# A change to a kernel

A Trainium2 kernel in Tile. Each change is traced through the code before it is run; then its result is given, and at the end why.

## The inputs

From the reference program:

~~~python
D_MODEL = 1024
BATCH = 1
SEQ = 256
DEPTH = 2
POOL_WINDOWS = (2, 4, 8, 16)
POOL_GROUPS = len(POOL_WINDOWS)
POOL_GROUP_DIM = D_MODEL // POOL_GROUPS
POOL_WIDTH = POOL_GROUPS * POOL_GROUP_DIM
ATTN_GROUPS = ((128, 1), (512, 4), (2048, 16))
HEADS_PER_GROUP = 4
N_HEADS = HEADS_PER_GROUP * len(ATTN_GROUPS)
HEAD_DIM = D_MODEL // 8
ATTN_WIDTH = N_HEADS * HEAD_DIM
ATTN_OUT = HEADS_PER_GROUP * HEAD_DIM
Q_BLOCK = 64
NEG_INF = -1e30
N_BUCKETS = 32
MAX_DISTANCE = 1024
D_FF = ((8 * D_MODEL // 3 + 255) // 256) * 256
CONV_WIDTH = 3
EPS = 1e-6
SPLITS = [int(s) for s in np.cumsum([POOL_WIDTH, ATTN_WIDTH, ATTN_WIDTH, ATTN_WIDTH, D_MODEL])]
IN_WIDTH = POOL_WIDTH + 3 * ATTN_WIDTH + 2 * D_MODEL
kernel_name = "hybrid_pool_dilated_attn_convffn_encoder"
_drawn_inputs = setup_inputs
def setup_inputs(seed: int = 0) -> dict:
    key = jax.random.key(seed)
    ks = jax.random.split(key, 16)
    f32 = jnp.float32
    def nrm(k, shape, scale):
        return jax.random.normal(k, shape, f32) * scale
    return {
        "x": nrm(ks[0], (BATCH, SEQ, D_MODEL), 1.0),
        "w_in": nrm(ks[1], (DEPTH, D_MODEL, IN_WIDTH), D_MODEL ** -0.5),
        "w_pool": nrm(ks[2], (DEPTH, POOL_GROUPS, POOL_GROUP_DIM, POOL_GROUP_DIM), POOL_GROUP_DIM ** -0.5),
        "pool_scale": 1.0 + nrm(ks[3], (DEPTH, POOL_WIDTH), 0.02),
        "w_a": nrm(ks[4], (DEPTH, POOL_WIDTH, D_MODEL), POOL_WIDTH ** -0.5),
        "w_b": nrm(ks[5], (DEPTH, ATTN_OUT, D_MODEL), ATTN_OUT ** -0.5),
        "w_o": nrm(ks[6], (DEPTH, D_MODEL, D_MODEL), D_MODEL ** -0.5),
        "norm1": 1.0 + nrm(ks[7], (DEPTH, D_MODEL), 0.02),
        "norm2": 1.0 + nrm(ks[8], (DEPTH, D_MODEL), 0.02),
        "w_up": nrm(ks[9], (DEPTH, D_MODEL, 2 * D_FF), D_MODEL ** -0.5),
        "conv_w": nrm(ks[10], (DEPTH, CONV_WIDTH, D_FF), CONV_WIDTH ** -0.5),
        "conv_b": nrm(ks[11], (DEPTH, D_FF), 0.01),
        "w_down": nrm(ks[12], (DEPTH, D_FF, D_MODEL), D_FF ** -0.5),
        "rel_bias": nrm(ks[13], (N_BUCKETS, N_HEADS), 0.2),
        "norm_f": 1.0 + nrm(ks[14], (D_MODEL,), 0.02),
    }
def setup_inputs(seed=0):
    import zlib
    import numpy as np
    out = dict(_drawn_inputs(seed))
    spreads = {}
    factors = {'pool_scale': 4.464,
     'norm1': 3.899,
     'norm2': 2.82,
     'conv_b': 8.0,
     'rel_bias': 3.55,
     'norm_f': 2.887}
    for name, (base, spread) in spreads.items():
        noise = np.random.default_rng([zlib.crc32(name.encode()), seed]).standard_normal(out[name].shape)
        drawn = base * np.exp(spread * noise) if base else spread * noise
        out[name] = __import__('jax').numpy.asarray(drawn.astype(out[name].dtype))
    for name, factor in factors.items():
        out[name] = (out[name] * factor).astype(out[name].dtype)
    return out
~~~

## The kernel

This version passes the check below. Parts that the changes do not touch are left out, as marked.

~~~python
from contextlib import ExitStack
import numpy as np
import concourse.bass as bass
import concourse.tile as tile
from concourse import mybir
from concourse._compat import with_exitstack
from concourse.masks import make_identity
F32 = mybir.dt.float32
F32R = mybir.dt.float32r
AF = mybir.ActivationFunctionType
ALU = mybir.AluOpType
AX = mybir.AxisListType
P = 128
D = 1024
S = 256
DEPTH = 2
KD = D // P
HD = 128
HPG = 4
NG = 3
NH = HPG * NG
AW = NH * HD
DFF = 2816
NF = DFF // P
EPS = 1e-6
NEG = -(2.0**100)
WINDOWS = (2, 4, 8, 16)
PAD = 8
C_Q, C_K, C_V, C_GP, C_GA = 1024, 1024 + AW, 1024 + 2 * AW, 1024 + 3 * AW, 2048 + 3 * AW
NT = 5
WARM = (5, 1, 2, 1)
PAIRS = (2, 4, 0, 1, 3, 5)
LAG = 6
ENTRY = 4
HALVES = (slice(0, 512), slice(512, D))
SEGMENTS = (HALVES, (slice(0, 512), slice(512, 768), slice(768, D)))
def _buckets(rel):
    n = -rel
    ret = (n < 0).astype(np.int32) * 16
    n = np.abs(n)
    large = 8 + (np.log(np.maximum(n, 1) / 8) / np.log(1024 / 8) * 8).astype(np.int32)
    large = np.minimum(large, 15)
    return (ret + np.where(n < 8, n, large)).astype(np.int32)
# ... lines 44 to 56 left out
def _edge_table():
    rows = []
    for w in WINDOWS:
        h = w // 2
        left = [w / (i + h) for i in range(h)]
        right = [w / (S - i + h) for i in range(S - h + 1, S)]
        rows.append(left + right + [1.0] * (16 - w + 1))
    return np.asarray(rows, np.float32).reshape(1, 64)
class Weights:
    RAW, BUFS, LOOK = 3, 5, 3
    def __init__(self, tc, pool, idle):
        self.tc, self.nc, self.pool, self.idle = tc, tc.nc, pool, idle
        self.loads, self.pieces = [], []
        self.n_loaded, self.n_split, self.n_got = 0, 0, 0
        self.raw, self.split = {}, {}
        self.live = set()
        self.behind, self.n_behind = (), 0
        self.n_scaled, self.gains = 0, None
    def add(self, src, shape, cuts, tag=None):
        n = len(self.loads)
        self.loads.append((src, shape, tag))
        return [(n, cut, c_shape) for cut, c_shape in cuts]
    def use(self, pieces, slots=()):
        slots = list(slots) + [None] * len(pieces)
        self.pieces += [p + (slot,) for p, slot in zip(pieces, slots)]
    def load(self, upto):
        while self.n_loaded < min(upto, len(self.loads)):
            src, shape, tag = self.loads[self.n_loaded]
            name = f"raw{self.n_loaded}"
            if tag is None:
                t = self.pool.tile([P, *shape], F32, tag="raw", bufs=self.RAW, name=name)
            else:
                t = self.idle.tile([P, *shape], F32, tag=tag, name=name)
            self.nc.sync.dma_start(out=t, in_=src)
            self.raw[self.n_loaded] = t
            self.n_loaded += 1
    def load_by(self, n):
        src, shape, tag = self.loads[self.n_loaded]
        t = self.pool.tile([P, *shape], F32, tag="raw", bufs=self.RAW, name=f"raw{self.n_loaded}")
        self.raw[self.n_loaded] = t
        self.n_loaded += 1
        step = shape[0] // n
        for c in range(0, shape[0], step):
            self.nc.sync.dma_start(out=t[:, c : c + step], in_=src[:, c : c + step])
            yield
    def queue_behind(self, insts, n):
        self.behind, self.n_behind = insts, self.n_split + n
    def _split(self, upto):
        nc = self.nc
        first = self.n_split
# ... lines 107 to 122 left out
    def open_next(self):
        nc, i = self.nc, self.n_split
        n, cut, shape, slot = self.pieces[i]
        if slot is None:
            self.live.add(i)
            h, l = (
                self.pool.tile([P, *shape], F32R, tag=tag, bufs=self.BUFS, name=f"{tag}{i}")
                for tag in ("wh", "wl")
            )
        else:
            tag, part, of = (*slot, 0, 1)[:3]
            if part == 0:
                self.shared = self.idle.tile([P, of, 2, *shape], F32R, tag=tag, name=f"{tag}{i}")
# ... lines 136 to 144 left out
        def scaled(j):
            k = (i * shape[0] + j) % KD
            g = self.gains[:, k : k + 1]
            return (
                lambda: nc.scalar.activation(h[:, j], src[:, j], AF.Copy, scale=g),
                lambda: nc.vector.scalar_tensor_tensor(
                    out=l[:, j], in0=src[:, j], scalar=g, in1=h[:, j].bitcast(F32),
                    op0=ALU.mult, op1=ALU.subtract,
                ),
            )
        return [scaled(j) for j in range(shape[0])]
    def get(self, look=LOOK):
        i = self.n_got
        self.n_got += 1
        self._split(i + 1 + look)
        return i, self.split[i]
    def free(self, i):
        self.live.discard(i)
@with_exitstack
def encoder(ctx, tc, x, w_in, w_pool, pool_scale, w_a, w_b, w_o, norm1, norm2, w_up, conv_w,
            conv_b, w_down, rel_bias, norm_f, onehot, edges, out):
    nc = tc.nc
    const = ctx.enter_context(tc.tile_pool(name="const", bufs=1))
    wpool = ctx.enter_context(tc.tile_pool(name="weights", bufs=1))
    big = ctx.enter_context(tc.tile_pool(name="big", bufs=1))
    sm = ctx.enter_context(tc.tile_pool(name="small", bufs=2))
    acc = ctx.enter_context(tc.tile_pool(name="acc", bufs=4, space=bass.MemoryType.PSUM))
    mmp = ctx.enter_context(tc.tile_pool(name="mmp", bufs=4, space=bass.MemoryType.PSUM))
    dram = ctx.enter_context(tc.tile_pool(name="dram", bufs=1, space=bass.MemoryType.DRAM))
    W = Weights(tc, wpool, big)
    def cols(w, c0):
        src = w[:, c0 : c0 + 256].rearrange("(k p) c -> p k c", p=P)
        return W.add(
            src, (8, 256), [((lambda t, j=j: t[:, :, j * P : (j + 1) * P]), (8, P)) for j in (0, 1)]
        )
    def rows(w, r0, n=2, c0=0, width=1024, tag=None, pieces=2):
        src = w[r0 : r0 + n * P, c0 : c0 + width].rearrange("(k p) c -> p k c", p=P)
        h = n // pieces
        return W.add(
            src, (n, width), [((lambda t, j=j: t[:, j * h : (j + 1) * h, :]), (h, width)) for j in range(pieces)],
            tag,
        )
    for l in range(DEPTH):
        for g in range(NG):
            c0 = C_V + g * 512
            slots = (("m2", 0, 2), ("m2", 1, 2), ("ybig",), ("at2",)) if g == 0 else ()
            for j in range(2):
                tag = "k1" if l == 0 and g == 1 and j == 0 else None
                W.use(rows(w_in[l], j * 512, 4, c0, 512, tag), slots[2 * j : 2 * j + 2])
        if l == 0:
            W.n_scaled = len(W.pieces)
        for c in range(3, -1, -1):
            W.use(cols(w_in[l], c * 256))
# ... lines 198 to 221 left out
        for c in range(4):
            W.use(rows(w_o[l], c * 256))
        slots = (("v1",), ("ybig",), ("at2",))
        for j in range(2):
            W.use(rows(w_up[l], j * 512, 4, 0, 512), slots[2 * j : 2 * j + 2])
        for f in range(0, NF, 2):
            a = cols(w_up[l], f * P) if f >= ENTRY else []
            g = cols(w_up[l], DFF + f * P)
            W.use([a[0], g[0], a[1], g[1]] if a else g)
            if f >= LAG:
                W.use(rows(w_down[l], (f - LAG) * P))
        for f in range(NF - LAG, NF, 2):
            W.use(rows(w_down[l], f * P))
    h = const.tile([P, 2, D], F32, name="h")
    xv = x[0].rearrange("(m t) d -> m t d", t=2)
    def gain(src):
        g = sm.tile([P, D], F32, tag="gain", bufs=1, name="gain")
        nc.sync.dma_start(out=g, in_=src.partition_broadcast(P))
        return g
    ident = const.tile([P, P], F32, name="ident")
    mhalf = const.tile([P, 1], F32, name="mhalf")
    gcol = const.tile([P, KD], F32, name="gcol")
    def begin():
        rows8 = sm.tile([KD, P], F32, tag="gain", bufs=1, name="grows")
        nc.scalar.dma_start(out=rows8, in_=norm1[0].rearrange("(k p) -> k p", p=P))
        first, second = W.load_by(4), W.load_by(2)
        def part_of_x(t, n):
            nc.sync.dma_start(out=h[:, t, HALVES[n]], in_=xv[:, t, HALVES[n]])
        part_of_x(0, 0)
        next(first)
        part_of_x(1, 0)
        for _ in range(3):
            next(first)
        part_of_x(0, 1)
        part_of_x(1, 1)
# ... lines 257 to 259 left out
        ones = sm.tile([P, P], F32, tag="s", name="ones")
        nc.vector.memset(ones, 1.0)
        make_identity(nc, ident)
        nc.vector.memset(mhalf, -0.5)
        ps = mmp.tile([P, P], F32, tag="mm", name="gain_ps")
        warm(ps, ones, WARM[0])
        nc.tensor.transpose(ps[:, 0:KD], rows8, ident[:KD, :KD])
        nc.vector.tensor_copy(gcol, ps[:, 0:KD])
        ps = mmp.tile([P, P], F32, tag="mm", name="warm_ps")
        warm(ps, ones, WARM[1])
        return lambda n: warm(ps, ones, n)
    def warm(ps, a, n):
        for _ in range(n):
            nc.tensor.matmul(ps, a, a, start=True, stop=True)
    prm = const.tile([P, DEPTH, 96], F32, name="prm")
    hps = const.tile([P, DEPTH, 8], F32, name="hps")
    edge = const.tile([P, 4, 16], F32, name="edge")
    def load_params():
        nc.sync.dma_start(out=edge.rearrange("p a b -> p (a b)"), in_=edges[0].partition_broadcast(P))
        for l in range(DEPTH):
            rowst = sm.tile([96, P], F32, tag="s", name="prow")
            nc.sync.dma_start(out=rowst[0:66, :], in_=conv_w[l].rearrange("w (f p) -> (w f) p", p=P))
            nc.sync.dma_start(out=rowst[66:88, :], in_=conv_b[l].rearrange("(f p) -> f p", p=P))
            nc.sync.dma_start(out=rowst[88:96, :], in_=pool_scale[l].rearrange("(f p) -> f p", p=P))
            pt = mmp.tile([P, 512], F32, tag="mm", name="prm_ps")
            nc.tensor.transpose(pt[:, :96], rowst, ident[:96, :96])
            nc.vector.tensor_copy(prm[:, l, :], pt[:, :96])
            nc.vector.tensor_scalar_mul(hps[:, l, :], prm[:, l, 88:96], 0.5)
    bt = const.tile([P, HPG, NT * P], F32, name="bt")
    def load_bias():
        oh = big.tile([P, NT * 256], F32, tag="ybig", name="onehot_sb")
        nc.gpsimd.memset(oh, 0.0)
        rb = sm.tile([P, P], F32, tag="s", name="rb")
        nc.gpsimd.memset(rb, 0.0)
        for r in (0, 64):
            nc.sync.dma_start(out=oh[r : r + 33, :], in_=onehot)
            for g in range(NG):
                cc = slice(32 * g, 32 * g + HPG)
                nc.sync.dma_start(out=rb[r : r + 32, cc], in_=rel_bias[:, g * HPG : (g + 1) * HPG])
        for g in range(NG):
            nc.gpsimd.memset(rb[32:33, 32 * g : 32 * g + HPG], 1.0)
        rr = sm.tile([P, P], F32R, tag="ms", name="rr")
        nc.vector.tensor_copy(rr, rb)
        nc.vector.tensor_sub(
            out=rr[64:96], in0=rb[64:96], in1=rr[64:96].bitcast(F32)
        )
        ohr = big.tile([P, NT * 256], F32R, tag="m2", name="onehot_r")
        nc.scalar.copy(out=ohr, in_=oh)
        return rr, ohr
    def build_bias(rr, ohr):
        fsb = big.tile([96, NT * 256], F32, tag="q1", name="fsb")
        for c0, groups in ((0, (0, 0)), (512, (0, 1)), (1024, (2,))):
            width = 256 * len(groups)
            ps = acc.tile([P, 512], F32, tag="acc", name="f_ps")
            nc.tensor.matmul(ps[:, :width], rr, ohr[:, c0 : c0 + width], start=True, stop=True)
            for j, g in enumerate(groups):
                cc = slice(j * 256, (j + 1) * 256)
                rows = slice(32 * g, 32 * g + HPG)
                nc.vector.tensor_copy(fsb[rows, c0 + j * 256 : c0 + (j + 1) * 256], ps[rows, cc])
            yield
        n = HPG * NT * 256
        fd = dram.tile([1, n], F32, name="fd")
        fv = fd[0].rearrange("(h e) -> h e", h=HPG)
        for g, cc in enumerate((slice(0, 768), slice(768, 1024), slice(1024, 1280))):
            nc.sync.dma_start(out=fv[:, cc], in_=fsb[32 * g : 32 * g + HPG, cc])
        sk = dram.tile([P, n + 1], F32, name="sk")
        nc.sync.dma_start(out=sk[:, 0:n], in_=fd[0].partition_broadcast(P))
        for blk, kind in enumerate((2, 0, 1, 3, 4)):
            src = bass.AP(
                sk.tensor, sk.offset + kind * 256 + 127, [[n, P], [NT * 256, HPG], [1, P]]
            )
            nc.sync.dma_start(out=bt[:, :, blk * P : (blk + 1) * P], in_=src)
        yield
    def bias_of(t, hh):
        if t == 0:
            return bt[:, hh, P:].rearrange("p (a b) -> p a b", a=2)
        b = bt[:, hh, 0:256]
        (pstep, pn), _ = b.ap
        return bass.AP(b.tensor, b.offset, [[pstep, pn], [3 * P, 2], [1, 256]])
    class Norm:
        def __init__(self, fin, ahead=None):
            self.fin, self.ahead = fin, ahead
            self.xn = big.tile([P, 2, D], F32, tag="xn", name="xn")
            self.ss = [sm.tile([P, 4], F32, tag="ss", name="ss") for _ in range(2)]
        def add(self, t, n, cc, ps=None):
            ss = self.ss[t]
            if ps is not None:
                nc.vector.tensor_add(out=h[:, t, cc], in0=ps, in1=h[:, t, cc])
            junk = sm.tile([P, 512], F32, tag="s", name="junk")
            nc.scalar.activation(
                junk[:, 0 : cc.stop - cc.start], h[:, t, cc], AF.Square, scale=D**-0.5,
                accum_out=ss[:, n : n + 1],
            )
            if self.ahead is not None:
                nc.vector.tensor_mul(out=self.xn[:, t, cc], in0=h[:, t, cc], in1=self.ahead[:, cc])
            if n == 0:
                nc.gpsimd.tensor_scalar_add(ss[:, 3:4], ss[:, 0:1], EPS)
            else:
                nc.gpsimd.tensor_add(out=ss[:, 3:4], in0=ss[:, 3:4], in1=ss[:, n : n + 1])
            if cc.stop == D:
                r = sm.tile([P, 1], F32, tag="rstd", name="rstd")
# ... lines 361 to 363 left out
    def to_channels(x2, psum, g):
        tag = "acc" if psum is acc else "mm"
        def fin(t, r, xn):
            for n in range(4):
                cc = slice(n * 256, (n + 1) * 256)
                nc.vector.scalar_tensor_tensor(
                    out=xn[:, cc], in0=h[:, t, cc], scalar=r[:, 0:1], in1=g[:, cc],
                    op0=ALU.mult, op1=ALU.mult,
                )
            for n in range(2):
                pt = psum.tile([P, 4, P], F32, tag=tag, name="xt_ps")
                ks = slice(4 * n, 4 * n + 4)
                for k in range(4):
                    c0 = (4 * n + k) * P
                    nc.tensor.transpose(pt[:, k, :], xn[:, c0 : c0 + P], ident)
                oh, ol = (x2[:, ks, part, t, :] for part in (0, 1))
                last = [
                    nc.scalar.copy(out=oh, in_=pt),
                    nc.vector.tensor_sub(out=ol, in0=pt, in1=oh.bitcast(F32)),
                ]
                if n == 0:
                    yield
            if t == 1:
                W.queue_behind(last, 6)
        return fin
    def store(t, r, xn):
        ov = out[0].rearrange("(m t) d -> m t d", t=2)
        nc.vector.tensor_scalar_mul(xn[:, 0:512], xn[:, 0:512], r[:, 0:1])
        nc.sync.dma_start(out=ov[:, t, 0:512], in_=xn[:, 0:512])
        nc.scalar.mul(out=xn[:, 512:], in_=xn[:, 512:], mul=r[:, 0:1])
        nc.sync.dma_start(out=ov[:, t, 512:], in_=xn[:, 512:])
        yield
    def chunk_mm(ps, wh, wl, xh, xl, nk):
        for k in range(nk):
            nc.tensor.matmul(ps, wh(k), xh[:, k], start=(k == 0), stop=False)
            nc.tensor.matmul(ps, wh(k), xl[:, k], start=False, stop=False)
            nc.tensor.matmul(ps, wl(k), xh[:, k], start=False, stop=(k == nk - 1))
    def two_sums(ps, wh, wl, x2, nk):
        for k in range(nk):
            nc.tensor.matmul(ps, wh(k), x2[:, k], start=(k == 0), stop=False)
        for k in range(nk):
            nc.tensor.matmul(ps[:, 1], wl(k), x2[:, k, 0], start=False, stop=(k == nk - 1))
    def proj(x2):
        i, (wh, wl) = W.get()
        ps = mmp.tile([P, 2, S], F32, tag="mm", name="proj_ps")
        two_sums(ps, lambda k: wh[:, k, :], lambda k: wl[:, k, :], x2, KD)
        W.free(i)
        return ps[:, 0], ps[:, 1]
    def halves(a):
        return a.rearrange("p (t m) -> p t m", t=2)
    def in_order(a):
        return a.rearrange("p (m t) -> p t m", t=2)
    def add_up(out, sums):
        nc.scalar.copy(out=out, in_=sums[1])
        nc.vector.tensor_add(out=out, in0=sums[0], in1=out)
    def row_mm(ps, ah, al, wh, wl, first, last):
        nc.tensor.matmul(ps, ah, wh, start=first, stop=False)
        nc.tensor.matmul(ps, ah, wl, start=False, stop=False)
        nc.tensor.matmul(ps, al, wh, start=False, stop=last)
    def residual_mm(parts, n, done, hold=4, fill=None):
        ps = [[acc.tile([P, 512], F32, tag="acc", name="res_ps") for _ in range(2)] for _ in range(2)]
        def one(part, ps_, t, cc, start, stop):
            ah, al, wh, wl = part
            row_mm(ps_, ah[:, t], al[:, t], wh[:, 0, cc], wl[:, 0, cc], start, stop)
        held = []
        for k in range(n):
# ... lines 430 to 432 left out
            if k < n - hold:
                for t in range(2):
                    for c in range(2):
                        one(part, ps[t][c], t, slice(c * 512, c * 512 + 512), k == 0, False)
                W.free(i)
            else:
                held.append((i, part))
            yield
        then, half = None, None
        for t in range(2):
            for m, cc in enumerate(SEGMENTS[t]):
                c, c0 = divmod(cc.start, 512)
                res = ps[t][c][:, c0 : c0 + cc.stop - cc.start]
                if c0:
                    nc.vector.tensor_add(out=h[:, t, cc], in0=res, in1=h[:, t, cc])
                    res = mmp.tile([P, cc.stop - cc.start], F32, tag="mm", name="res2_ps")
                for j, (i, part) in enumerate(held):
                    one(part, res, t, cc, c0 != 0 and j == 0, j == hold - 1)
                if half:
                    run(half)
                    half = None
                if then and m:
                    half = then()
                    next(half)
                    then = None
                then = done(t, m, cc, res) or then
        if half:
            run(half)
        rest = fill() if fill else None
        half = then()
        next(half)
# ... lines 464 to 468 left out
    def run(gen):
        for _ in gen:
            pass
    def v_tile():
        return acc.tile([P, 512], F32, tag="acc", name="v_ps")
    def v_sum(ps, x2, t, n, piece):
        _, (wh, wl) = piece
        passes = [(0, wh, 0), (0, wl, 0), (1, wh, 0), (0, wh, 1), (0, wl, 1), (1, wh, 1)]
        for m, (part, w, j) in enumerate(passes):
            nc.tensor.matmul(
                ps, x2[:, 2 * n + j, part, t, :], w[:, j, :], start=(n + m == 0),
                stop=(n == 3 and m == 5),
            )
    def two_parts(tag, name):
        return big.tile([P, KD, 2, 2, P], F32R, tag=tag, name=name)
    def begin_values_of_x():
        more = begin()
        W.gains = gcol
        raw_x = [
            big.tile([P, KD, 2, P], F32R, tag=tag, name=name) for tag, name in (("xn", "xuh"), ("q1", "xul"))
        ]
        xuh, xul = raw_x
        ss = [sm.tile([P, 4], F32, tag="ss", name="ss") for _ in range(2)]
        rs = [sm.tile([P, 1], F32, tag="rstd", name="rstd") for _ in range(2)]
        def turn_x(t, c0, n=4):
            ks = slice(c0, c0 + n)
            pt = mmp.tile([P, n, P], F32, tag="mm", name="xt_ps")
            for k in range(n):
                nc.tensor.transpose(pt[:, k, :], h[:, t, (c0 + k) * P : (c0 + k + 1) * P], ident)
            def keep():
                nc.scalar.copy(out=xuh[:, ks, t, :], in_=pt)
                nc.vector.tensor_sub(out=xul[:, ks, t, :], in0=pt, in1=xuh[:, ks, t, :].bitcast(F32))
            return keep
        def square(t, n):
            cc = HALVES[n]
            junk = sm.tile([P, 512], F32, tag="p", bufs=3, name="junk")
            if n == 0:
                nc.scalar.activation(
                    junk, h[:, t, cc], AF.Square, scale=D**-0.5, accum_out=ss[t][:, n : n + 1]
                )
            else:
                nc.vector.scalar_tensor_tensor(
                    out=junk, in0=h[:, t, cc], scalar=1.0 / D, in1=h[:, t, cc],
                    op0=ALU.mult, op1=ALU.mult, accum_out=ss[t][:, n : n + 1],
                )
            if n == 0:
                nc.gpsimd.tensor_scalar_add(ss[t][:, 3:4], ss[t][:, 0:1], EPS)
            else:
                nc.gpsimd.tensor_add(out=ss[t][:, 3:4], in0=ss[t][:, 3:4], in1=ss[t][:, 1:2])
                return nc.gpsimd.tensor_tensor(out=rs[t], in0=ss[t][:, 3:4], in1=mhalf, op=ALU.pow)
        def whole(n, tag):
            ks = slice(4 * n, 4 * n + 4)
            f = big.tile([P, 4, 2, P], F32, tag=tag, name="xu")
            nc.vector.tensor_add(out=f, in0=xuh[:, ks].bitcast(F32), in1=xul[:, ks].bitcast(F32))
            return f
        ps = [v_tile() for _ in range(2)]
        chunks, pieces = {}, []
        def split(k):
            if k % 2 == 0:
                pieces.append(W.n_split)
                chunks[k], chunks[k + 1] = W.open_next()
            return chunks[k]
        def product(t, k, kind):
            wh, wl = W.split[pieces[k // 2]]
            a, w = {"hh": (xuh, wh), "lh": (xul, wh), "hl": (xuh, wl)}[kind]
            first = k == 0 and kind == "hh"
            last = k == KD - 1 and kind == ("lh" if t else "hl")
            return nc.tensor.matmul(ps[t], a[:, k, t, :], w[:, k % 2, :], start=first, stop=last)
        def both(k):
            hi, lo = split(k)
            hi()
            return lo()
        def products(*steps):
            for t, k, kinds in steps:
                for kind in kinds:
                    last = product(t, k, kind)
            return last
        keep = turn_x(0, 0, 2), turn_x(0, 2, 2)
        more(WARM[2])
        keep[0]()
        both(0)
        keep[1]()
        products((0, 0, ("hh", "lh")))
        keep = turn_x(1, 0)
        products((0, 0, ("hl",)))
        more(WARM[3])
        keep()
        both(1)
        products((1, 0, ("hh", "hl", "lh")), *((t, 1, ("hh", "lh", "hl")) for t in range(2)))
        both(2)
        products(*((t, 2, ("hh", "lh", "hl")) for t in range(2)))
        keep = turn_x(0, 4)
        both(3)
# ... lines 562 to 565 left out
        keep()
        products((0, 3, ("hh", "lh", "hl")))
        keep = turn_x(1, 4)
        both(4)
        keep()
        W.load(5)
        products((1, 3, ("hh", "lh", "hl")), (0, 4, ("hh", "lh", "hl")))
        both(5)
        pool = square(1, 1)
        products((1, 4, ("hh", "lh", "hl")), (0, 5, ("hh", "lh", "hl")))
        for k in range(6, KD):
            both(k)
            products((1, k - 1, ("hh", "lh", "hl")), (0, k, ("hh", "lh", "hl")))
        f1 = whole(1, "k0")
        pe = products((1, KD - 1, ("hh", "hl", "lh")))
        W.load(6)
        W.n_got = W.n_split
# ... lines 583 to 587 left out
    def first_values(rs, raw_x, fs, done, pe, keep_values):
        xuh, xul = raw_x
        x2 = two_parts("x", "x2")
        rows = mmp.tile([P, 2, P], F32, tag="mm", name="r_ps")
        with tc.issue_after(pe.ins):
            for t in range(2):
                nc.tensor.transpose(rows[:, t, :], rs[t][:, 0:1].to_broadcast([P, P]), ident)
        for k in range(0, KD, 2):
            f = fs[k // 4][:, k % 4 : k % 4 + 2]
# ... lines 597 to 601 left out
            oh, ol = (x2[:, k : k + 2, part] for part in (0, 1))
            nc.scalar.copy(out=oh, in_=f)
            nc.vector.tensor_sub(out=ol, in0=f, in1=oh.bitcast(F32))
        ps = done
        for g in range(NG):
            held = [W.get() for _ in range(4)] if g + 1 < NG else []
            for t in range(2):
                keep_values(t, g, ps[t], rs)
            ps = [v_tile() for _ in range(2)]
            for t in range(2):
                for n, (_, (wh, wl)) in enumerate(held):
                    for j in range(2):
                        k = 2 * n + j
                        for m, (a, w) in enumerate(((xuh, wh), (xuh, wl), (xul, wh))):
                            nc.tensor.matmul(
                                ps[t], a[:, k, t, :], w[:, j, :], start=(k + m == 0),
                                stop=(k == KD - 1 and m == 2),
# ... lines 619 to 622 left out
    for l in range(DEPTH):
        vh = big.tile([P, 2, 512], F32R, tag="v0", name="vh")
        vl = big.tile([P, 2, 512], F32R, tag="gates", name="vl")
        v = big.tile([P, 2, 2 * 512], F32, tag="v1", name="v")
        def keep_values(t, g, ps, r=None):
            out = v[:, t, (g - 1) * 512 : g * 512] if g else vh[:, t]
            if r is None:
                nc.scalar.copy(out=out, in_=ps)
                if g == 0:
                    nc.vector.tensor_sub(out=vl[:, t], in0=ps, in1=vh[:, t].bitcast(F32))
            else:
                nc.scalar.mul(out=out, in_=ps, mul=r[t][:, 0:1])
                if g == 0:
# ... lines 636 to 639 left out
        if l == 0:
            with tc.manual_schedule():
                begun = begin_values_of_x()
            x2 = first_values(*begun, keep_values)
        else:
            for g in range(NG):
                held = begun[0] if g == 0 else [W.get() for _ in range(4)]
                for t in range(2):
                    if g + t == 0:
                        ps = begun[1]
                    else:
                        ps = v_tile()
                        for n in range(4):
# ... lines 653 to 661 left out
        plh = big.tile([P, KD, 2, P], F32R, tag="ybig", name="plh")
        pll = big.tile([P, KD, 2, P], F32R, tag="xn", name="pll")
        pooled = {}
        for gi in range(3, -1, -1):
            w = WINDOWS[gi]
            u = sm.tile([P, 2, S + 2 * PAD], F32, tag="u", name="u")
# ... lines 668 to 675 left out
            while sh < w:
                nxt = sm.tile([P, 2, S + 2 * PAD], F32, tag="us", name="us")
# ... lines 678 to 687 left out
            if hw > 1:
                e = edge[:, gi, hw : w - 1].unsqueeze(1).to_broadcast([P, 2, hw - 1])
                r = slice(o + S - hw + 1, o + S)
                nc.vector.tensor_mul(out=cur[:, :, r], in0=cur[:, :, r], in1=e)
            pd = sm.tile([P, 2, S], F32, tag="us", name="pd")
# ... lines 693 to 697 left out
            pd = pd.rearrange("p k (m t) -> p k t m", t=2)
            nc.scalar.copy(out=ph, in_=pd)
            nc.vector.tensor_sub(out=pl, in0=pd, in1=ph.bitcast(F32))
            pooled[gi] = (ph, pl)
        def pool_out(po2):
            for j in range(2):
                i, (wh, wl) = W.get()
                for gg in range(2):
                    ph, pl = pooled[2 * j + gg]
                    for oc in range(2):
                        ps = mmp.tile([P, 2, P], F32, tag="mm", name="pool_ps")
                        cc = slice(oc * P, (oc + 1) * P)
                        chunk_mm(
                            ps, lambda k: wh[:, 2 * gg + k, cc], lambda k: wl[:, 2 * gg + k, cc], ph, pl, 2
# ... lines 712 to 717 left out
                            op0=ALU.mult, op1=ALU.subtract,
                        )
                    if gg:
                        W.free(i)
                    yield
        qh = big.tile([P, HPG, 2, P], F32R, tag="q0", name="qh")
        kh = big.tile([P, HPG, 2, P], F32R, tag="k0", name="kh")
        q = big.tile([P, NH - HPG, 2, P], F32, tag="q1", name="q")
        kk = big.tile([P, NH - HPG, 2, P], F32, tag="k1", name="k")
        at2 = big.tile([P, HPG, 2, 2, P], F32R, tag="at2", name="at2")
        probs, ptiles = {}, {}
        def scores(hh):
            for t in range(2):
                ps = acc.tile([P, 512], F32, tag="acc", name="s_ps")
                for m, (a, b) in enumerate(((qh, kh), (qh, kl), (ql, kh))):
                    nc.tensor.matmul(
                        ps[:, 0:256], a[:, hh, t, :], b[:, hh].rearrange("p t m -> p (t m)"),
                        start=(m == 0), stop=(m == 2),
                    )
                for g in (1, 2):
                    nc.tensor.matmul(
                        ps[:, 128 + g * 128 : 256 + g * 128], q[:, (g - 1) * HPG + hh, t, :],
                        kk[:, (g - 1) * HPG + hh, t, :],
                        start=True, stop=True,
                    )
                s = sm.tile([P, 512], F32, tag="s", name="s")
                nc.vector.tensor_add(
                    out=s.rearrange("p (a b) -> p a b", a=2), in0=ps.rearrange("p (a b) -> p a b", a=2),
                    in1=bias_of(t, hh),
                )
                nm = sm.tile([P, 1], F32, tag="nm", name="nm")
                nc.vector.tensor_reduce(out=nm, in_=s, axis=AX.X, op=ALU.max, negate=True)
                z = sm.tile([P, 1], F32, tag="z", name="z")
                p = sm.tile([P, 512], F32, tag="p", bufs=3, name="p")
                nc.scalar.activation(p, s, AF.Exp, bias=nm[:, 0:1], accum_out=z)
                rz = sm.tile([P, 1], F32, tag="rz", name="rz")
                nc.vector.reciprocal(rz, z)
                nc.vector.tensor_scalar(
                    out=p, in0=p, scalar1=rz[:, 0:1], scalar2=0.5, op0=ALU.mult, op1=ALU.mult
                )
                probs[hh, t] = p
        def turn(hh):
            pth = sm.tile([P, 2, 2, P], F32R, tag="pth", bufs=1, name="pth")
            ptl = sm.tile([P, 2, 2, P], F32R, tag="us", name="ptl")
            pt = sm.tile([P, 2, 2, P], F32, tag="pt", bufs=1, name="pt")
            for t in range(2):
                ps = acc.tile([P, 4, P], F32, tag="acc", name="pt_ps")
                for b in range(4):
                    nc.tensor.transpose(ps[:, b, :], probs[hh, t][:, b * P : (b + 1) * P], ident)
                nc.scalar.copy(out=pth[:, :, t, :], in_=ps[:, 0:2, :])
                if t == 0:
                    nc.scalar.copy(out=pt[:, :, t, :], in_=ps[:, 2:4, :])
                else:
                    nc.vector.tensor_copy(pt[:, :, t, :], ps[:, 2:4, :])
                nc.vector.tensor_sub(
                    out=ptl[:, :, t, :], in0=ps[:, 0:2, :], in1=pth[:, :, t, :].bitcast(F32)
                )
            ptiles[hh] = pth, ptl, pt
        def weigh(hh):
            pth, ptl, pt = ptiles[hh]
            ps = acc.tile([P, 2, P], F32, tag="acc", name="o_ps")
            for kc in range(2):
                c = slice(hh * P, (hh + 1) * P)
                for m, (a, b) in enumerate(((vh, pth), (vh, ptl), (vl, pth))):
                    nc.tensor.matmul(ps, a[:, kc, c], b[:, kc], start=(kc + m == 0), stop=False)
            for g in (1, 2):
                hd = (g - 1) * HPG + hh
                for t in range(2):
                    nc.tensor.matmul(
                        ps[:, t, :], v[:, t, hd * P : (hd + 1) * P], pt[:, g - 1, t, :],
                        start=False, stop=(g == 2 and t == 1),
                    )
            oh, ol = at2[:, hh, 0], at2[:, hh, 1]
            nc.scalar.copy(out=oh, in_=ps)
            nc.vector.tensor_sub(out=ol, in0=ps, in1=oh.bitcast(F32))
        steps = []
        for pair in ((0, 1), (2, 3)):
            a, b = pair
            steps += [(scores, a), (turn, a), (scores, b), (weigh, a), (turn, b), (weigh, b)]
        def step():
            if steps:
                f, hh = steps.pop(0)
                f(hh)
        for m, c in enumerate(PAIRS):
            if m == 1:
                po2 = two_parts("m2", "po2")
                pool_parts = pool_out(po2)
            if m == 2:
                qkl = big.tile([P, 2, HPG, 2, P], F32R, tag="xn", name="qkl")
                ql, kl = qkl[:, 0], qkl[:, 1]
            for n in range(4):
                if m == 1:
                    next(pool_parts)
                src, rest = (halves(a) for a in proj(x2))
                hd = 2 * c + n % 2
                scale = HD**-0.5 if n < 2 else 1.0
                if hd < HPG:
                    hi, lo = ((qh, ql) if n < 2 else (kh, kl))
                    nc.scalar.mul(out=hi[:, hd], in_=src, mul=scale)
                    nc.vector.scalar_tensor_tensor(
                        out=lo[:, hd], in0=src, scalar=scale, in1=hi[:, hd].bitcast(F32),
                        op0=ALU.mult, op1=ALU.subtract,
                    )
                    nc.vector.scalar_tensor_tensor(
                        out=lo[:, hd], in0=rest, scalar=scale, in1=lo[:, hd].bitcast(F32),
                        op0=ALU.mult, op1=ALU.add,
                    )
                else:
                    o = (q if n < 2 else kk)[:, hd - HPG]
                    nc.scalar.mul(out=o, in_=rest, mul=scale)
                    nc.vector.scalar_tensor_tensor(
                        out=o, in0=src, scalar=scale, in1=o, op0=ALU.mult, op1=ALU.add
                    )
                if m >= 3 and n % 2:
                    step()
        pa = big.tile([P, KD, S], F32, tag="ybig", name="pa")
        for c in range(KD):
            add_up(pa[:, c, :], proj(po2))
            if c not in (1, 6):
                step()
        assert not steps
        gates = big.tile([P, 4, S], F32, tag="gates", name="gates")
        def gate(c):
            th = gates[:, c % 4, :]
            add_up(th, proj(x2))
            nc.scalar.activation(th, th, AF.Tanh, scale=0.5)
            return th
        for c in range(KD):
            th = gate(c)
            nc.vector.scalar_tensor_tensor(
                out=pa[:, c, :], in0=th, scalar=1.0, in1=pa[:, c, :], op0=ALU.add, op1=ALU.mult
            )
        m2 = big.tile([P, 2, KD, 2, P], F32R, tag="m2", name="m2")
        mh, ml = m2[:, 0], m2[:, 1]
        for c4 in range(2):
            ths = [gate(4 * c4 + j) for j in range(4)]
            for j2 in range(2):
                i, (wh, wl) = W.get()
                for j in range(2):
                    c = 4 * c4 + 2 * j2 + j
                    ps = mmp.tile([P, 2, S], F32, tag="mm", name="b_ps")
                    cc = slice(j * P, (j + 1) * P)
                    two_sums(ps, lambda k: wh[:, k, cc], lambda k: wl[:, k, cc], at2, 4)
                    m = sm.tile([P, S], F32, tag="u", name="m")
                    add_up(m, (ps[:, 0], ps[:, 1]))
# ... lines 863 to 866 left out
                    m = halves(m)
                    nc.scalar.copy(out=mh[:, c], in_=m)
                    nc.vector.tensor_sub(out=ml[:, c], in0=m, in1=mh[:, c].bitcast(F32))
                W.free(i)
        x2 = two_parts("x", "x2")
        norm = Norm(to_channels(x2, acc, g2))
        entry = []
        def begin_mlp():
            ps, held = v_tile(), [W.get() for _ in range(4)]
            for n in range(3):
                v_sum(ps, x2, 0, n, held[n])
            entry.extend((held, ps))
            return lambda: v_sum(ps, x2, 0, 3, held[3])
        run(residual_mm(lambda k: (mh[:, k], ml[:, k]), KD, norm.add, fill=begin_mlp))
        g1 = gain(norm1[l + 1] if l + 1 < DEPTH else norm_f)
        acth, actl = (
            [
                big.tile([P, n, 2, P], F32R, tag=f"{tag}{j}", name=f"act{tag}{j}")
                for j, n in enumerate((HPG, NH - HPG))
            ]
            for tag in "qk"
        )
        acts = {}
        a_first = big.tile([P, ENTRY, S], F32, tag="gates", name="a_first")
        def keep_entry(ps):
            r = sm.tile([P, ENTRY * P], F32, tag="p", bufs=3, name="a_rows")
            nc.scalar.copy(out=r, in_=ps)
            return r
        def turn_entry(t, r):
            pt = mmp.tile([P, ENTRY, P], F32, tag="mm", name="a_turn")
            for f in range(ENTRY):
                nc.tensor.transpose(pt[:, f, :], r[:, f * P : (f + 1) * P], ident)
            av = a_first.rearrange("p f (m t) -> p f m t", t=2)[:, :, :, t]
            nc.vector.tensor_copy(av, pt)
        held, ps = entry
        first = keep_entry(ps)
        ps = v_tile()
        for n in range(4):
            v_sum(ps, x2, 1, n, held[n])
            if n == 1:
                turn_entry(0, first)
        for i, _ in held:
            W.free(i)
        last = keep_entry(ps)
        g_first = [proj(x2)]
        turn_entry(1, last)
        def up(f):
            w0, w1, w2, b = (prm[:, l, j * NF + f : j * NF + f + 1] for j in range(4))
            if f < ENTRY:
                a = a_first[:, f, :]
            else:
                a = sm.tile([P, S], F32, tag="u", name="a")
                add_up(in_order(a), [halves(b) for b in proj(x2)])
            sums = g_first.pop() if f == 0 else proj(x2)
            y = sm.tile([P, S], F32, tag="s", name="y")
            nc.scalar.activation(y, a, AF.Identity, bias=b, scale=w1)
            nc.vector.scalar_tensor_tensor(
                out=y[:, 1:], in0=a[:, : S - 1], scalar=w0, in1=y[:, 1:], op0=ALU.mult, op1=ALU.add
            )
            nc.vector.scalar_tensor_tensor(
                out=y[:, : S - 1], in0=a[:, 1:], scalar=w2, in1=y[:, : S - 1],
                op0=ALU.mult, op1=ALU.add,
            )
            g = sm.tile([P, 2, P], F32, tag="p", bufs=3, name="g")
            add_up(g, [halves(a) for a in sums])
            c = float(np.sqrt(2.0 / np.pi))
            y2 = sm.tile([P, S], F32, tag="us", name="y2")
            nc.scalar.activation(y2, y, AF.Square, scale=float(np.sqrt(0.044715)))
            nc.vector.scalar_tensor_tensor(
                out=y2, in0=y2, scalar=1.0, in1=y, op0=ALU.add, op1=ALU.mult
            )
            nc.scalar.activation(y2, y2, AF.Tanh, scale=c)
            nc.vector.scalar_tensor_tensor(
                out=y2, in0=y2, scalar=1.0, in1=y, op0=ALU.add, op1=ALU.mult
            )
            nc.vector.scalar_tensor_tensor(
                out=g, in0=in_order(y2), scalar=0.5, in1=g, op0=ALU.mult, op1=ALU.mult
            )
            n = f % NH
            ah, al = (x[n >= HPG][:, n - HPG * (n >= HPG)] for x in (acth, actl))
            nc.scalar.copy(out=ah, in_=g)
            nc.vector.tensor_sub(out=al, in0=g, in1=ah.bitcast(F32))
            acts[f] = (ah, al)
        late = {}
        begun = []
        def begin_values():
            ps, held = v_tile(), [W.get() for _ in range(4)]
            for n in range(3):
                v_sum(ps, x2, 0, n, held[n])
            begun.extend((held, ps))
            return lambda: v_sum(ps, x2, 0, 3, held[3])
        down = residual_mm(
            lambda k: acts[k], NF, lambda *a: late["norm"].add(*a),
            fill=begin_values if l + 1 < DEPTH else None,
        )
        for f in range(0, NF, 2):
# ... lines 963 to 967 left out
        if l + 1 < DEPTH:
            x2 = two_parts("x", "x2")
            late["norm"] = Norm(to_channels(x2, mmp, g1))
        else:
            late["norm"] = Norm(store, g1)
        run(down)
_INS = ['x', 'w_in', 'w_pool', 'pool_scale', 'w_a', 'w_b', 'w_o', 'norm1', 'norm2', 'w_up', 'conv_w',
        'conv_b', 'w_down', 'rel_bias', 'norm_f']
_OUTS = [((1, S, D), 'float32')]
def kernel(**inputs):
# ... lines 978 to 984 left out
    for name, a in given.items():
        arrays[f"in_{name}_dram"] = a
        args.append(
            nc.dram_tensor(f"in_{name}_dram", a.shape, mybir.dt.from_np(a.dtype), kind="ExternalInput").ap()
        )
    for i, (shape, dtype) in enumerate(_OUTS):
        dt = mybir.dt.from_np(np.dtype(dtype))
        args.append(nc.dram_tensor(f"out_{i}_dram", shape, dt, kind="ExternalOutput").ap())
    with tile.TileContext(nc) as tc:
        encoder(tc, *args)
    r = _run(nc, [arrays], core_ids=[0])
    got = tuple(r.results[0][f"out_{i}_dram"] for i in range(len(_OUTS)))
    return got[0]
~~~

## The check

Each version is built for the chip and then run in the instruction-level simulator with its race detector on. The run must end, and the outputs must be finite and agree with the reference within bounds. A version can fail by a data race, a semaphore race, a deadlock, NaN or inf, wrong values, a read of memory that it has not written, or a refusal by the build. The simulator fills memory that was never written with NaN and refuses most reads of bytes that still belong to an earlier tile. Tile gives a tile its slot at its first write; tiles of one tag take their slots in the order in which the code first writes them, while other ready work may be reordered; a deadlock over slots is found when the kernel is built.

## Change 1, to the kernel above

~~~diff
--- before.py
+++ after.py
@@ -298,7 +298,7 @@
                 nc.sync.dma_start(out=rb[r : r + 32, cc], in_=rel_bias[:, g * HPG : (g + 1) * HPG])
         for g in range(NG):
             nc.gpsimd.memset(rb[32:33, 32 * g : 32 * g + HPG], 1.0)
-        rr = sm.tile([P, P], F32R, tag="ms", name="rr")
+        rr = big.tile([P, P], F32R, tag="at2", name="rr")
         nc.vector.tensor_copy(rr, rb)
         nc.vector.tensor_sub(
             out=rr[64:96], in0=rb[64:96], in1=rr[64:96].bitcast(F32)
@@ -479,6 +479,11 @@
                 ps, x2[:, 2 * n + j, part, t, :], w[:, j, :], start=(n + m == 0),
                 stop=(n == 3 and m == 5),
             )
+    def blocks(out, in_, quarters):
+        for i in quarters:
+            for j in range(4):
+                a, b = slice(32 * i, 32 * i + 32), slice(32 * j, 32 * j + 32)
+                nc.vector.transpose(out=out[b, :, :, a], in_=in_[a, :, :, b])
     def two_parts(tag, name):
         return big.tile([P, KD, 2, 2, P], F32R, tag=tag, name=name)
     def begin_values_of_x():
@@ -501,7 +506,7 @@
             return keep
         def square(t, n):
             cc = HALVES[n]
-            junk = sm.tile([P, 512], F32, tag="p", bufs=3, name="junk")
+            junk = sm.tile([P, 512], F32, tag="s", name="junk")
             if n == 0:
                 nc.scalar.activation(
                     junk, h[:, t, cc], AF.Square, scale=D**-0.5, accum_out=ss[t][:, n : n + 1]
@@ -727,6 +732,7 @@
         at2 = big.tile([P, HPG, 2, 2, P], F32R, tag="at2", name="at2")
         probs, ptiles = {}, {}
         def scores(hh):
+            probs[hh] = sm.tile([P, 2, 512], F32, tag="s", name="probs")
             for t in range(2):
                 ps = acc.tile([P, 512], F32, tag="acc", name="s_ps")
                 for m, (a, b) in enumerate(((qh, kh), (qh, kl), (ql, kh))):
@@ -740,7 +746,7 @@
                         kk[:, (g - 1) * HPG + hh, t, :],
                         start=True, stop=True,
                     )
-                s = sm.tile([P, 512], F32, tag="s", name="s")
+                s = probs[hh][:, t]
                 nc.vector.tensor_add(
                     out=s.rearrange("p (a b) -> p a b", a=2), in0=ps.rearrange("p (a b) -> p a b", a=2),
                     in1=bias_of(t, hh),
@@ -748,31 +754,27 @@
                 nm = sm.tile([P, 1], F32, tag="nm", name="nm")
                 nc.vector.tensor_reduce(out=nm, in_=s, axis=AX.X, op=ALU.max, negate=True)
                 z = sm.tile([P, 1], F32, tag="z", name="z")
-                p = sm.tile([P, 512], F32, tag="p", bufs=3, name="p")
+                p = s
                 nc.scalar.activation(p, s, AF.Exp, bias=nm[:, 0:1], accum_out=z)
                 rz = sm.tile([P, 1], F32, tag="rz", name="rz")
                 nc.vector.reciprocal(rz, z)
                 nc.vector.tensor_scalar(
                     out=p, in0=p, scalar1=rz[:, 0:1], scalar2=0.5, op0=ALU.mult, op1=ALU.mult
                 )
-                probs[hh, t] = p
-        def turn(hh):
-            pth = sm.tile([P, 2, 2, P], F32R, tag="pth", bufs=1, name="pth")
-            ptl = sm.tile([P, 2, 2, P], F32R, tag="us", name="ptl")
-            pt = sm.tile([P, 2, 2, P], F32, tag="pt", bufs=1, name="pt")
-            for t in range(2):
-                ps = acc.tile([P, 4, P], F32, tag="acc", name="pt_ps")
-                for b in range(4):
-                    nc.tensor.transpose(ps[:, b, :], probs[hh, t][:, b * P : (b + 1) * P], ident)
-                nc.scalar.copy(out=pth[:, :, t, :], in_=ps[:, 0:2, :])
-                if t == 0:
-                    nc.scalar.copy(out=pt[:, :, t, :], in_=ps[:, 2:4, :])
-                else:
-                    nc.vector.tensor_copy(pt[:, :, t, :], ps[:, 2:4, :])
-                nc.vector.tensor_sub(
-                    out=ptl[:, :, t, :], in0=ps[:, 0:2, :], in1=pth[:, :, t, :].bitcast(F32)
-                )
-            ptiles[hh] = pth, ptl, pt
+        def turn(hh, n):
+            if n == 0:
+                ptiles[hh] = sm.tile([P, 4, 2, P], F32, tag="pt", bufs=1, name="pt")
+            pt = ptiles[hh]
+            blocks(
+                pt.rearrange("p c t q -> p t c q"), probs[hh].rearrange("p t (c k) -> p t c k", c=4),
+                range(2 * n, 2 * n + 2),
+            )
+            if n:
+                pth = sm.tile([P, 2, 2, P], F32R, tag="us", name="pth")
+                ptl = sm.tile([P, 2, 2, P], F32R, tag="us", name="ptl")
+                nc.scalar.copy(out=pth, in_=pt[:, 0:2])
+                nc.vector.tensor_sub(out=ptl, in0=pt[:, 0:2], in1=pth.bitcast(F32))
+                ptiles[hh] = pth, ptl, pt[:, 2:4]
         def weigh(hh):
             pth, ptl, pt = ptiles[hh]
             ps = acc.tile([P, 2, P], F32, tag="acc", name="o_ps")
@@ -791,13 +793,13 @@
             nc.scalar.copy(out=oh, in_=ps)
             nc.vector.tensor_sub(out=ol, in0=ps, in1=oh.bitcast(F32))
         steps = []
-        for pair in ((0, 1), (2, 3)):
-            a, b = pair
-            steps += [(scores, a), (turn, a), (scores, b), (weigh, a), (turn, b), (weigh, b)]
+        for a, b in ((0, 1), (2, 3)):
+            steps += [(scores, a), (scores, b), (turn, a, 0), (turn, a, 1), (weigh, a)]
+            steps += [(turn, b, 0), (turn, b, 1), (weigh, b)]
         def step():
             if steps:
-                f, hh = steps.pop(0)
-                f(hh)
+                f, *which = steps.pop(0)
+                f(*which)
         for m, c in enumerate(PAIRS):
             if m == 1:
                 po2 = two_parts("m2", "po2")
@@ -828,13 +830,12 @@
                     nc.vector.scalar_tensor_tensor(
                         out=o, in0=src, scalar=scale, in1=o, op0=ALU.mult, op1=ALU.add
                     )
-                if m >= 3 and n % 2:
+                if m >= 3 and n and len(steps) > 8:
                     step()
         pa = big.tile([P, KD, S], F32, tag="ybig", name="pa")
         for c in range(KD):
             add_up(pa[:, c, :], proj(po2))
-            if c not in (1, 6):
-                step()
+            step()
         assert not steps
         gates = big.tile([P, 4, S], F32, tag="gates", name="gates")
         def gate(c):
@@ -888,8 +889,9 @@
         )
         acts = {}
         a_first = big.tile([P, ENTRY, S], F32, tag="gates", name="a_first")
-        def keep_entry(ps):
-            r = sm.tile([P, ENTRY * P], F32, tag="p", bufs=3, name="a_rows")
+        rows_of_a = big.tile([P, 2, ENTRY * P], F32, tag="m2", name="a_rows")
+        def keep_entry(t, ps):
+            r = rows_of_a[:, t]
             nc.scalar.copy(out=r, in_=ps)
             return r
         def turn_entry(t, r):
@@ -899,7 +901,7 @@
             av = a_first.rearrange("p f (m t) -> p f m t", t=2)[:, :, :, t]
             nc.vector.tensor_copy(av, pt)
         held, ps = entry
-        first = keep_entry(ps)
+        first = keep_entry(0, ps)
         ps = v_tile()
         for n in range(4):
             v_sum(ps, x2, 1, n, held[n])
@@ -907,7 +909,7 @@
                 turn_entry(0, first)
         for i, _ in held:
             W.free(i)
-        last = keep_entry(ps)
+        last = keep_entry(1, ps)
         g_first = [proj(x2)]
         turn_entry(1, last)
         def up(f):
~~~

### Trace

1. The hunks, in order.
 - `rr` moves from `sm` tag "ms" to `big` tag "at2".
 - A new helper `blocks` issues `nc.vector.transpose` on 32x32 blocks.
 - The `square` junk moves from "p" (3 buffers) to "s" (2).
 - `scores` makes one `probs` tile [P, 2, 512] in "s"; `s` and `p` become views of it, with the exponential in place.
 - `turn` drops the PE transposes and the PSUM tile `pt_ps`, runs in two halves, widens "pt" to [P, 4, 2, P], and puts `pth` in "us" beside `ptl`.
 - `steps` holds 16 entries; `step()` calls are re-placed.
 - `a_rows` moves from "p" to `big` tag "m2", one tile indexed by t.

2. Space, per partition. "s" grows from 2 x 2048 to 2 x 4096 (+4096). "p" falls from 3 x 2048 to 3 x 1024, if `g` is its largest remaining user (-3072). "pth" goes (-2048). "ms" goes if `rr` was its only user (-1024). "pt" goes from 2048 to 4096 (+2048). The sum is 0 bytes. In "us", `pth` takes 2048 B, while `nxt` already takes 2 x 272 x 4 = 2176 B. In "at2", `rr` takes 512 B of 8192. In "m2", `rows_of_a` takes 4096 B of 16384. No growth in total.

3. `rr` in "at2". Could it fall between a weight piece and its readers? The layer-0 pieces of V group 0 take m2, m2, ybig, at2, opened by `split(k)` at k = 0, 2, 4, 6. The call of `load_bias` is among lines left out. The same function writes `oh` in "ybig" and `ohr` in "m2", which already share slots with pieces 0 to 2, so the call has to come after those. Nothing printed suggests a call between pieces 2 and 3: `both(6)` and the code around it are shown without it. After piece 3, `rr` waits for the products that read it. Its readers outside `load_bias` are the three matmuls in `build_bias`, and `bt`, which `scores` reads, depends on them.

4. The next "at2" writer is `at2` in `weigh(0)`, after `scores(0)` has read `bt` through `bias_of`. So `rr` has no pending reader by then and the tag order is piece 3, `rr`, `at2`. `rr` is written over all 128 partitions by `tensor_copy(rr, rb)` before `rr[64:96]` is changed.

5. `square` in "s". Two slots instead of three: can a junk tile wait on something later? "s" first holds `ones`, last read by `more(WARM[3])`, before `both(1)`. The only printed call is `square(1, 1)` after `both(5)`; the others lie in lines left out. No junk is read, so each is released by its own write, and every wait is on an earlier instruction.

6. Addressing of `blocks`. `in_` is probs as [p, t, c, k], `out` is pt as [p, t, c, q]. For i = 0, j = 0: `in_[0:32, :, :, 0:32]` to `out[0:32, :, :, 0:32]`, eight blocks of 32x32, one per (t, c). For i = 1, j = 3: queries 32..63, keys 96..127 to partitions 96..127, columns 32..63. For i = 3, j = 0: queries 96..127 to columns 96..127 of partitions 0..31. Each block gives pt[k, c, t, q] = probs[q, t, c*128 + k]. The Trainium skill's VectorE page states that a DVE transpose works on independent 32x32 blocks from SBUF to SBUF, which is why the i, j loop moves the blocks itself.

7. Legality. Both operands are F32 in SBUF, start at 0, 32, 64 or 96, span 32 partitions, and have three free dimensions (2, 4, 32). Input dims t (512) and c (128) are uniform; output steps are 128, 256, 1. The instruction has one SBUF input, so the two-inputs-in-different-quadrants hang on that VectorE page does not apply to it. The Trainium skill does not restrict the block transpose to 2-byte data; that limit is given for the DMA transpose.

8. Coverage of `pt`. `turn(hh, 0)` covers i = 0, 1 and `turn(hh, 1)` covers i = 2, 3, each with j = 0..3, so every partition and column is written before `nc.scalar.copy(out=pth, in_=pt[:, 0:2])`. `weigh` then uses `b[:, kc]` with layout [chunk, t, q], as before, and `pt[:, g - 1, t, :]` on `pt[:, 2:4]`, so g = 1 is chunk 2 and g = 2 is chunk 3. The old code stored `ps[:, 2:4, :]` in the same order. The values match.

9. In-place scores. `s = probs[hh][:, t]`; the add writes it, the max reads it, `activation(p, s, AF.Exp, ...)` reads and writes identical elements, and `tensor_scalar` scales them. Bias `nm` is read from its own tile and `z` is separate. Tile orders these by their accesses. Identical patterns are not the partial overlap that breaks 2-port modes.

10. `pth.bitcast(F32)` is called on the tile itself, not a slice. Tiles already serve as access patterns: `sk.tensor`, `sk.offset`, `edge.rearrange`. This does not look like a refusal.

11. Steps. Per pair: scores a, scores b, turn a 0, turn a 1, weigh a, turn b 0, turn b 1, weigh b, so 16 in all. Calls at m = 3: n = 1, 2, 3 run scores 0, scores 1, turn 0/0. At m = 4: turn 0/1, weigh 0, turn 1/0. At m = 5: turn 1/1, weigh 1; at n = 3 `len(steps)` is 8 and stops. The `pa` loop makes 8 calls, so `assert not steps` holds.

12. Heads needed. `scores(0)` needs heads 0, 4, 8 and `scores(1)` needs 1, 5, 9: PAIRS 2, 4, 0 are done at m = 0, 1, 2. `scores(2)` and `scores(3)` need 2, 6, 10 and 3, 7, 11, done after m = 5. No head is read early.

13. Slots for the steps. "s" has 2: probs 0, probs 1; probs 2 needs probs 0 released, last read in `turn(0, 1)`, earlier in code. "pt" has 1: `turn(1, 0)` follows `weigh(0)`. "us" has 2: `pth`, `ptl` of head 0, read last in `weigh(0)`; head 1's pair comes in `turn(1, 1)`, afterwards. No other "us" tile is printed between. No cycle of slots appears, and PSUM use only shrinks.

14. `rows_of_a` in "m2". The previous tenant `m2` is read by `residual_mm` through `mh`, `ml`, whose run ends before `keep_entry(0, ps)`. The copy waits for those matmuls, all earlier on PE than anything needing the copy. `turn_entry(0, first)` reads row 0 while row 1 is written later; the halves are disjoint. The next tenant is layer 1's piece with slot ("m2", 0, 2), whose opening comes from the `W.get` look-ahead near the end of w_down, after `turn_entry(1, last)`.

15. Weighing. No fault is established. The riskiest new access is the `rr` tile in "at2", since the call of `load_bias` is not printed; the shared "ybig" and "m2" tenants in that function, and `weigh(0)` following `bias_of`, support it. Second is the cross-quadrant block transpose, closed by `out=out[b, :, :, a], in_=in_[a, :, :, b]`. The forecast is a pass.

Verdict before the run: it passes the check (chance of passing: 85 in 100).

### Result

The version passed the check. It also gave the right result on a Trainium2 chip.

## Why change 1 passed

A near version read memory that it had not written, or went out of bounds:

~~~text
RuntimeError: Attempt to read data for sbuf tensor k_767 (id: 118) accessed memory that's potentially conflicting with
  - raw2_102 (line 89, id: 20)
~~~

From that version to this one:

~~~diff
--- before.py
+++ after.py
@@ -793,10 +793,8 @@
             nc.scalar.copy(out=oh, in_=ps)
             nc.vector.tensor_sub(out=ol, in0=ps, in1=oh.bitcast(F32))
-        steps = [(scores, 0), (scores, 1)]
-        for hh in range(HPG):
-            steps += [(turn, hh, 0), (turn, hh, 1)]
-            if hh + 2 < HPG:
-                steps.append((scores, hh + 2))
-            steps.append((weigh, hh))
+        steps = []
+        for a, b in ((0, 1), (2, 3)):
+            steps += [(scores, a), (scores, b), (turn, a, 0), (turn, a, 1), (weigh, a)]
+            steps += [(turn, b, 0), (turn, b, 1), (weigh, b)]
         def step():
             if steps:
@@ -833,12 +831,11 @@
                         out=o, in0=src, scalar=scale, in1=o, op0=ALU.mult, op1=ALU.add
                     )
-                if m >= 3 and (m, n) != (3, 0):
+                if m >= 3 and n and len(steps) > 8:
                     step()
         pa = big.tile([P, KD, S], F32, tag="ybig", name="pa")
         for c in range(KD):
             add_up(pa[:, c, :], proj(po2))
-            if c not in (0, 4):
-                step()
-        assert not steps, steps
+            step()
+        assert not steps
         gates = big.tile([P, 4, S], F32, tag="gates", name="gates")
         def gate(c):
~~~

The order of the steps was the easiest thing to break. Each head group is projected per `PAIRS = (2, 4, 0, 1, 3, 5)`: heads 6 and 7 at m = 4, heads 10 and 11 at m = 5, with `q` at n < 2 and `kk` at n = 2, 3. `scores(2)` reads heads 2, 6 and 10; `scores(3)` reads 3, 7 and 11.

In the near version `scores(2)` is the fifth step. Steps run at every n from (3, 1), so it falls at m = 4, n = 1. There `q` for head 6 exists, but `kk[:, 2]` is written only at n = 2. `kk`, named `k`, has tag "k1", whose earlier tenant is the third load, `raw2`. The message names exactly `k_767` and `raw2_102`.

The passing version issues three steps at m = 3, three at m = 4 and two at m = 5; then `len(steps) > 8` is false. The first eight steps touch heads 0, 1 and their partners only, all projected by m = 2. `scores(2)` runs first in the `pa` loop, after every projection. The rule, that most reads need their bytes written earlier in the code, comes from the check and the message.

The trace in hindsight. The forecast was right. Steps 11 and 12 decided it: the count of eight steps left after m = 5, n = 2, and the heads each `scores` reads, both recounted and correct. Step 15 nevertheless ranked `rr` in "at2" as the riskiest access, not this order. Steps 2, 3 and 14 rested on left-out lines: other users of "p" and "ms", the call of `load_bias`, and the body of `_split`. The result settles those doubts for this version, and the chip run settles the F32 block transpose of steps 6 and 7.

To carry over. When a change reorders steps interleaved with a producing loop, list for each step the last loop trip that writes any operand it reads, and check that the issue condition holds the step until after that trip.
